# A change to a kernel

A Trainium2 kernel in raw Bass. Each change is traced through the code before it is run; then its result is given, and at the end why.

## The inputs

From the reference program:

~~~python
D_MODEL = 1024
BATCH = 1
SEQ = 256
DEPTH = 2
GRID_W = 64
HEAD_DIM = 64
NORM_EPS = 1e-6
RW_HEADS = 8
RW_DIM = RW_HEADS * HEAD_DIM
DECAY_RANK = 64
ICLR_RANK = 64
GATE_RANK = 128
RWKV_GN_EPS = 64e-5
RW_IN = 3 * RW_DIM + DECAY_RANK + ICLR_RANK + GATE_RANK
ATT_HEADS = 8
ATT_KV_HEADS = 2
ATT_DIM = ATT_HEADS * HEAD_DIM
ATT_KV_DIM = ATT_KV_HEADS * HEAD_DIM
ATT_IN = ATT_DIM + 2 * ATT_KV_DIM
Q_BLOCK = 128
ROPE_THETA = 10000.0
E_IN = RW_IN + ATT_IN
GLA_HEADS = 4
GLA_DK = D_MODEL // 2
GLA_DV = D_MODEL
GLA_DKH = GLA_DK // GLA_HEADS
GLA_DVH = GLA_DV // GLA_HEADS
GLA_GATE_RANK = 16
GLA_GATE_NORM = 16.0
GLA_CHUNK = 64
O_IN = 2 * GLA_DK + GLA_DV + GLA_GATE_RANK + GLA_DV
D_FF = 2816
N_EXPERTS = 8
TOP_K = 2
D_FF_EXPERT = 3584
MOE_BLOCK = 128
N_EVEN = (DEPTH + 1) // 2
N_ODD = DEPTH // 2
kernel_name = 'hybrid_rwkv7_gqa_gla_moe_encoder'
~~~

The reference program's inputs, by name, type and shape:

~~~text
x: float32 [1, 256, 1024]
e_norm1: float32 [1, 1024]
e_w_in: float32 [1, 1024, 2560]
e_shift_mu: float32 [1, 1792]
e_w0_f: float32 [1, 512]
e_w_up_f: float32 [1, 64, 512]
e_w0_b: float32 [1, 512]
e_w_up_b: float32 [1, 64, 512]
e_a0_f: float32 [1, 512]
e_a_up_f: float32 [1, 64, 512]
e_a0_b: float32 [1, 512]
e_a_up_b: float32 [1, 64, 512]
e_g_up: float32 [1, 128, 512]
e_k_k: float32 [1, 512]
e_k_a: float32 [1, 512]
e_r_k: float32 [1, 512]
e_gn_w: float32 [1, 512]
e_gn_b: float32 [1, 512]
e_q_norm: float32 [1, 64]
e_k_norm: float32 [1, 64]
e_w_out: float32 [1, 1024, 1024]
e_norm2: float32 [1, 1024]
e_ffn_gate: float32 [1, 1024, 2816]
e_ffn_up: float32 [1, 1024, 2816]
e_ffn_down: float32 [1, 2816, 1024]
o_norm1: float32 [1, 1024]
o_w_in: float32 [1, 1024, 3088]
o_gate_up_f: float32 [1, 16, 512]
o_gate_bias_f: float32 [1, 512]
o_gate_up_b: float32 [1, 16, 512]
o_gate_bias_b: float32 [1, 512]
o_out_norm: float32 [1, 256]
o_w_out: float32 [1, 1024, 1024]
o_norm2: float32 [1, 1024]
o_router: float32 [1, 1024, 8]
o_exp_gate: float32 [1, 8, 1024, 3584]
o_exp_up: float32 [1, 8, 1024, 3584]
o_exp_down: float32 [1, 8, 3584, 1024]
~~~

## The kernel

This version passes the check below. Parts that the changes do not touch are left out, as marked.

~~~python
import concourse.bass as bass
from concourse import mybir
from contextlib import ExitStack
import numpy as np
D, S = 1024, 256
P = 128
KT = D // P
TT = S // P
HD = 64
RW = 512
RT = RW // P
C = 64
NCH = S // C
RW_IN = 3 * RW + 64 + 64 + 128
ATT = 512
FF = 2816
FT = FF // P
E = 8
FE = 3584
FET = FE // P
CAP = 96
PASSES = -(-S // CAP)
GH = 4
GRANK = 16
RING = 4
GROUP = 3
# ... lines 27 to 30 left out
G_IN0 = 0
N_IN0 = 7
G_OUT0 = G_IN0 + N_IN0
N_OUT0 = 3
G_FFN = G_OUT0 + N_OUT0
G_IN1 = G_FFN + FT
N_IN1 = 8
G_OUT1 = G_IN1 + N_IN1
N_OUT1 = 3
G_MOE = G_OUT1 + N_OUT1
LEVELS = [1, 2, 4, 8, 16, 32]
def layout(parts):
    at, out = 0, {}
# ... lines 44 to 47 left out
CONST, N_CONST = layout(
# ... lines 49 to 57 left out
SMALL, N_SMALL = layout(
    [("up_f", RW), ("up_b", RW), ("g_up", RW), ("router", KT * E), ("w_gd", KT * GRANK)]
)
A_, R_, B_, K_ = 0, 2048, 4096, 6144
V_, GATE_, BONUS_, TEMP_ = 8192, 9216, 10240, 11264
# ... lines 63 to 68 left out
T_OUT0 = T_IN0 + 20
T_IN1 = T_OUT0 + KT
T_OUT1 = T_IN1 + 24
def program(nc, io):
    f32, i32, u32, f32r = mybir.dt.float32, mybir.dt.int32, mybir.dt.uint32, mybir.dt.float32r
# ... lines 74 to 76 left out
    mul, add, sub = ALU.mult, ALU.add, ALU.subtract
    ctx = ExitStack()
    def sb(name, shape, dt=f32):
        return ctx.enter_context(nc.sbuf_tensor(name, shape, dt))
    def sem(name):
        return ctx.enter_context(nc.semaphore(name))
    with ctx:
        ring = sb("ring", [P, RING, GROUP * D])
        xT = sb("xT", [P, KT, S])
        xn = sb("xn", [P, KT, S])
        const = sb("const", [P, N_CONST])
        param = sb("param", [P, N_PARAM])
        small = sb("small", [P, N_SMALL])
        rstd = sb("rstd", [P, S])
        scratch = nc.alloc_sbuf_tensor_at("scratch", [P, N_SCRATCH], f32, offset=TOP - 4 * N_SCRATCH)
        psum = ctx.enter_context(nc.psum_tensor("bank", [P, 8, 512], f32))
        ps = [psum[:, i] for i in range(8)]
        def cst(name):
            a, b = CONST[name]
            return const[:, a:b]
        def par(name, i=0):
            a = PARAM[name][0] + i
            return param[:, a:a + 1]
# ... lines 100 to 102 left out
        def area(at, *shape):
            n = int(np.prod(shape))
            v = scratch[:, at:at + n]
            if len(shape) == 1:
                return v
            names = "abcde"[:len(shape)]
            return v.rearrange(f"p ({' '.join(names)}) -> p {' '.join(names)}", **dict(zip(names, shape)))
        def two(b, n=2):
            return ps[b][:, :].rearrange("p (a b) -> p a b", a=n)
        def parts(name, at, shape):
            return tuple(nc.alloc_sbuf_tensor_at(f"{name}_{part}", [P] + shape, f32r, offset=TOP - 4 * (N_SCRATCH - a))
                         for part, a in zip(("high", "low"), at))
# ... lines 115 to 120 left out
        def split_product(out, left, right, start, stop, **flags):
            nc.tensor.matmul(out, left[0], right[0], start=start, stop=False, **flags)
            nc.tensor.matmul(out, left[0], right[1], start=False, stop=False, **flags)
            return nc.tensor.matmul(out, left[1], right[0], start=False, stop=stop, **flags)
# ... lines 125 to 129 left out
        tile_done = sem("tile_done")
        x_high_ready, x_split_ready = sem("x_high_ready"), sem("x_split_ready")
        dve_order, act_order = sem("dve_order"), sem("act_order")
        squares_ready, sum_ready, rstd_ready, xn_ready = (sem(n) for n in ("squares_ready", "sum_ready", "rstd_ready", "xn_ready"))
        dve_steps, act_steps = [0], [0]
        def dve_then(dve, instruction):
            instruction.then_inc(dve_order, 1)
            dve_steps[0] += 1
            dve.wait_ge(dve_order, dve_steps[0])
        def act_then(act, instruction):
            instruction.then_inc(act_order, 1)
            act_steps[0] += 1
            act.wait_ge(act_order, act_steps[0])
# ... lines 143 to 155 left out
        def load_ahead(sp, first, last):
            for g in range(first + RING, last + RING):
                load_group(sp, g, stream[g])
        def piece(v, slot, n):
            return v[:, slot, n * D:(n + 1) * D]
        def tile_parts(g, n):
            return tuple(piece(v, g % 2, n).rearrange("p (k n) -> p k n", k=KT) for v in w_split)
        def tile_pair(g):
            return tuple(v[:, g % 2, 0:2 * D].rearrange("p (k m n) -> p k m n", k=KT, m=2) for v in w_split)
        def split_high(act, g, free=None):
            act.wait_ge(slot_loaded[g % RING], 16 * (g // RING + 1))
            if free:
# ... lines 168 to 175 stand in the diff
                    dve.wait_ge(back_high, g + 1)
                last = low_part(piece(w_split[1], g % 2, n), piece(ring, g % RING, n), piece(w_split[0], g % 2, n))
                if n:
                    last.then_inc(back_split if n == 2 else front_split, 1)
        def tile_ready(pe, g, n):
            pe.wait_ge(back_split if n == 2 else front_split, g + 1)
        def x_high(act, src, pairs=range(4), ready=None):
            for j in pairs:
                if ready:
                    ready(j)
                high_part(x_split[0][:, 2 * j:2 * j + 2], src[:, 2 * j:2 * j + 2]).then_inc(x_high_ready, 1)
        def x_low(dve, m, src, pairs=range(4), before=0):
            for i, j in enumerate(pairs):
                dve.wait_ge(x_high_ready, 4 * m + before + i + 1)
                two_tiles = slice(2 * j, 2 * j + 2)
                low_part(x_split[1][:, two_tiles], src[:, two_tiles], x_split[0][:, two_tiles]).then_inc(x_split_ready, 1)
        def x_parts(k):
            return tuple(v[:, k] for v in x_split)
# ... lines 194 to 230 left out
        gate, bonus = area(GATE_, RT, S), area(BONUS_, RT, S)
# ... lines 232 to 238 left out
        v_tok, mix = sb("v_tok", [P, TT, P]), sb("mix", [P, 2, 14])
        shift_sums = [area(BONUS_ + 8, 2, S), area(TEMP_ + 2560, 2, S)]
        yT = xn
        probs = xn[:, 0:4].rearrange("p (u q) s -> p u q s", u=2)
        def slot_area(i, at, *shape):
            v = ring[:, i, at:at + int(np.prod(shape))]
            if len(shape) == 1:
                return v
            names = "abc"[:len(shape)]
            return v.rearrange(f"p ({' '.join(names)}) -> p {' '.join(names)}", **dict(zip(names, shape)))
# ... lines 249 to 255 left out
        factor = cols[:, 2].rearrange("p d t c -> p (d t c)")[:, 0:24].rearrange("p (s d t) -> p s d t", s=3, d=2)
# ... lines 257 to 262 left out
        def halves(v, n):
            return v[:, 2 * n:2 * n + 2]
# ... lines 265 to 279 left out
        with nc.Block(no_gpsimd_drain=True) as block:
            @block.sync
            def _(sp):
                for t in range(TT):
                    sp.dma_start(x_tok[:, t], io["x"][t * P:(t + 1) * P, :]).then_inc(x_loaded, 16)
                first = CONST["cos"][0]
                sp.dma_start(const[:, 0:first], io["const"][:, 0:first]).then_inc(consts_loaded, 16)
                sp.dma_start(param[:, :], io["param"]).then_inc(consts_loaded, 16)
                for g in range(N_IN0):
                    load_group(sp, g, stream[g])
                    if g == 1:
                        sp.dma_start(const[:, first:], io["const"][:, first:]).then_inc(rest_loaded, 16)
                        sp.dma_start(small[:, :], io["small"]).then_inc(rest_loaded, 16)
# ... lines 293 to 367 left out
                    nc.tensor.matmul(ps[4 + n][:, 0:b - a], cst("headsum"), sq_qk[:, a:b], start=True, stop=True).then_inc(qk_sum_ready, 1)
# ... lines 369 to 394 left out
                            last = nc.tensor.matmul(ps[bank][:, :], cst("headsum"), halves(kk_sq, n), start=True, stop=True)
# ... lines 396 to 410 left out
                    nc.tensor.matmul(ps[n][:, :], cst("headsum"), halves(bonus, n), start=True, stop=True).then_inc(bonus_sum, 1)
# ... lines 412 to 542 left out
            def _(dve):
# ... lines 544 to 678 left out
                for n in range(2):
                    dve.wait_ge(bonus_sum, n + 1)
                    dve_then(dve, nc.vector.tensor_tensor(halves(bonus, n), two(n), halves(v_in, n), mul))
        def tile8(at):
            return area(at, 8, C)
        slots = []
        for q in range(2):
            at = TEMP_ + q * 8 * 512
# ... lines 687 to 694 stand in the diff
                 "y_taken", "s_ready", "state_ready")
        (grams_ready, grams_taken_dve, grams_taken_act, w_ready, w_copied, u_ready, u_copied, y_ready, y_taken, s_ready,
         state_ready) = (sem(n) for n in names)
        level_done = [sem(f"level_done{q}") for q in range(2)]
        zx_ready = [sem(f"zx_ready{q}") for q in range(2)]
        step_ready = [sem(f"step_ready{q}") for q in range(2)]
        steps_set = sem("steps_set")
        def both(name):
            return cst(name).rearrange("p (d n) -> p d n", d=2).unsqueeze(2).to_broadcast([P, 2, RT, C])
        def dirs(v):
            return v.rearrange("p (d t) n -> p d t n", d=2)
        def bank8(b):
            return ps[b][:, :].rearrange("p (a n) -> p a n", n=C)
        def gram_groups(s):
            return 8 * min(s, 2) + 7 * max(s - 2, 0)
        def act_groups(s):
            return 4 * min(s, 2) + 3 * max(s - 2, 0)
        def turned_v(s, p, d, t):
            if s < 2:
                return slots[s]["Vt"][p, RT * d + t]
            return slots[NCH - 1 - s]["Vt"][p, RT * (1 - d) + t]
# ... lines 716 to 726 stand in the diff
                    c = s if d == 0 else NCH - 1 - s
                    return v[HD * h:HD * (h + 1), d, t, c * C:(c + 1) * C]
                def v_chunk(s, d, t, h):
                    c = s if d == 0 else NCH - 1 - s
                    return v_in[HD * h:HD * (h + 1), t, c * C:(c + 1) * C]
                def grams(s):
                    a_and_r = area(A_, 2, 2, RT, S)
                    def wait_for_bank(dve_count, act_count):
                        if s % 2:
                            if dve_count:
                                pe.wait_ge(grams_taken_dve, 4 * (s - 1) + dve_count)
                            if act_count:
                                pe.wait_ge(grams_taken_act, act_groups(s - 1) + act_count)
# ... lines 740 to 744 left out
                    for bank, left, dve_count, act_count in ((1, B, (2, 2), 1), (3, K, (3, 4), 0)):
                        for d in range(2):
                            wait_for_bank(dve_count[d], act_count)
                            c = s if d == 0 else NCH - 1 - s
                            for t in range(RT):
                                for h in range(2):
                                    rows = slice(HD * h, HD * (h + 1))
# ... lines 752 to 761 left out
                def rows(n, d, h):
                    h = (h + n * d) % 2
                    return slice(HD * h, HD * (h + 1))
                def level(n, q):
                    step, zx, end = slots[q]["steps"][n], slots[q]["ZX"], n == len(LEVELS) - 1
# ... lines 767 to 786 left out
                def recur(s):
# ... lines 788 to 795 left out
                        last = nc.tensor.matmul(bank8(2)[p, j], o["AK"][p, j], turned_v(s, p, d, t), start=(s == 0), stop=True)
# ... lines 797 to 800 left out
                        last = nc.tensor.matmul(bank8(3)[p, j], o["ZX"][p, j, C:], W[p, j], start=True, stop=True)
# ... lines 802 to 806 left out
                            nc.tensor.matmul(bank8(1)[p, j], o["Bt"][p, j], U[p, j], start=True, stop=False)
                            last = nc.tensor.matmul(bank8(1)[p, j], o["Kt"][p, j], turned_v(s, p, d, t), start=False, stop=True)
                        last.then_inc(s_ready, 1)
                    if s:
                        pe.wait_ge(y_taken, s)
# ... lines 812 to 815 left out
                        nc.tensor.matmul(bank8(0)[p, j], U[p, j], o["RB"][p, j], start=(s == 0), stop=False)
                        last = nc.tensor.matmul(bank8(0)[p, j], turned_v(s, p, d, t), o["RK"][p, j], start=False, stop=True)
                    last.then_inc(y_ready, 1)
                for s in range(0, NCH, 2):
                    if s:
                        pe.wait_ge(y_taken, s)
                        pe.wait_ge(state_ready, s)
                    grams(s)
                    grams(s + 1)
# ... lines 825 to 1015 stand in the diff
                    for m in range(2):
                        for k in range(KT):
                            if first and m == 0 and k % 2 == 0:
                                pe.wait_ge(x_split_ready, 4 * 2 + k // 2 + 1)
                            last = split_product(ps[PAIR_BANK[j % 4]][:, m * S:(m + 1) * S], (w[0][:, k, m], w[1][:, k, m]),
                                                 (x_gain[0][:, k], x_gain[1][:, k]), k == 0, k == KT - 1)
                        if first and m == 0:
                            norm_sum(pe, 1, squares1)
                    last.then_inc(pair_done, 1)
                def down(t, j, end=False):
                    w = tile_parts(G_FFN + j, 2)
                    pe.wait_ge(back_split, t + (G_FFN + 1))
                    pe.wait_ge(hidden_ready, t + 1)
# ... lines 1029 to 1044 left out
                for j, (kind, first, _) in enumerate(fills):
# ... lines 1046 to 1065 left out
                    else:
                        for i in range(first, first + (1 if kind == "q" else 2)):
# ... lines 1068 to 1073 left out
                            last.then_inc(tile_done, 1)
                    if j == 1:
# ... lines 1076 to 1078 left out
                        last.then_inc(scale_turned, 1)
                    if 1 <= j <= 4:
                        pe.wait_ge(low1_copied, 1)
                        pe.wait_ge(gates_loaded, 16)
                        if j >= 3:
                            pe.wait_ge(z_copied, 2 * (j - 2))
                        d, n = (j - 1) // 2, (j - 1) % 2
                        for h in (2 * n, 2 * n + 1):
                            last = nc.tensor.matmul(ps[5 + n][:, (h % 2) * S:(h % 2 + 1) * S],
                                                    gate_up[:, d * RW + h * P:d * RW + (h + 1) * P], low1[0:GRANK, :], start=True, stop=True)
# ... lines 1089 to 1095 stand in the diff
                def pair_high(j, i=0):
                    g = G_FFN + j
                    act.wait_ge(slot_loaded[g % RING], i * 16 + 16 * (g // RING + 1))
                    for n in range(2):
                        high_part(piece(w_split[0], g % 2, n), piece(ring, g % RING, n)).then_inc(front_high, 1)
                def down_high(j):
                    g = G_FFN + j
                    high_part(piece(w_split[0], g % 2, 2), piece(ring, g % RING, 2)).then_inc(back_high, 1)
                def hidden(t, j):
                    act.wait_ge(scaled_ready, t + 1)
                    nc.scalar.activation(silu_f[:, j % 2], scaled_f[:, j % 2, 0], ACT.Silu).then_inc(silu_ready, 1)
                    act.wait_ge(product_done, t + 1)
                    high_part(hidden_split[0][:, j % 2], hidden_f[:, j % 2]).then_inc(hidden_high, 1)
                act.wait_ge(tile_done, T_OUT0 + 2 * GROUP)
# ... lines 1110 to 1137 left out
                def z_copy(m):
                    d, n = m // 2, m % 2
                    act.wait_ge(z_ready, m + 1)
                    for h in (2 * n, 2 * n + 1):
                        nc.scalar.activation(G[:, d, h], ps[5 + n][:, (h % 2) * S:(h % 2 + 1) * S], ACT.Identity,
                                             bias=par("bias_b" if d else "bias_f", h)).then_inc(z_copied, 1)
                split = 2
                for j, (kind, first, i) in enumerate(fills):
# ... lines 1146 to 1149 left out
                    if kind == "v":
                        act.wait_ge(tile_done, T_IN1 + end)
                        for t in range(TT):
                            last = nc.scalar.activation(v1[:, t, i * S:(i + 1) * S], ps[j % 4][:, t * S:(t + 1) * S], ACT.Copy,
                                                        scale=token_scale[:, t:t + 1])
                        last.then_inc(v1_copied, 1)
                    elif kind == "gate":
                        act.wait_ge(proj1_copied, 7 + i)
# ... lines 1158 to 1160 left out
                    if j == 6:
                        act.wait_ge(abs_ready, 1)
                        act_then(act, nc.scalar.activation(run8, run8, ACT.Exp))
                        nc.scalar.activation(run8, run8, ACT.Ln, bias=par("one")).then_inc(log_ready, 1)
                    if j == 9:
                        act.wait_ge(run1_ready, 3)
                        for out, src, s in ((Q1[:, 0], run1[:, 0], GS), (K1[:, 0], run1[:, 0], -GS), (Q1[:, 1], G[:, 1], -GS),
                                            (K1[:, 1], G[:, 1], GS)):
                            nc.scalar.activation(flat(out), flat(src), ACT.Exp, scale=s).then_inc(scales1_ready, 1)
# ... lines 1170 to 1176 stand in the diff
                add_out(dve, 1, tile_done, T_OUT0 + 4)
                gained_low(dve, 1, "e_norm2", x_gain, 8)
                add_out(dve, 2, tile_done, T_OUT0 + 6)
                def pair_low(t, j):
                    g = G_FFN + j
                    for n in range(2):
                        dve.wait_ge(front_high, t * 2 + (2 * G_FFN + n + 1))
                        last = low_part(piece(w_split[1], g % 2, n), piece(ring, g % RING, n), piece(w_split[0], g % 2, n))
                    last.then_inc(front_split, 1)
                def down_low(t, j):
                    g = G_FFN + j
                    dve.wait_ge(back_high, t + (G_FFN + 1))
                    low_part(piece(w_split[1], g % 2, 2), piece(ring, g % RING, 2), piece(w_split[0], g % 2, 2)).then_inc(back_split, 1)
                def hidden(t, j):
                    dve.wait_ge(pair_done, t + 1)
# ... lines 1192 to 1294 left out
        with nc.Block(no_gpsimd_drain=True) as block:
# ... lines 1296 to 1662 left out
                    nc.vector.tensor_tensor(place[:, t, experts], cst("slots").unsqueeze(1).to_broadcast([P, n, CAP]),
                                            rank_p[:, t, experts].unsqueeze(2).to_broadcast([P, n, CAP]), ALU.is_equal).then_inc(placed, 1)
# ... lines 1665 to 1727 left out
        with nc.Block(no_gpsimd_drain=True) as block:
            @block.sync
            def _(sp):
                load_ahead(sp, G_OUT1, G_MOE)
                load_front(sp, RING, G_MOE + RING, G_MOE + 1)
                load_front(sp, RING + 1, G_MOE + RING + 1, G_MOE + 2)
                load_back(sp, RING, G_MOE + RING, G_MOE + 1)
                all_passes(sp, moe_loads)
# ... lines 1736 to 1752 left out
                nc.tensor.matmul(ps[5][:, 0:E], cst("before"), chosen[:, 0], start=True, stop=True)
                nc.tensor.matmul(ps[5][:, E:2 * E], cst("ones"), chosen[:, 0], start=True, stop=False)
                nc.tensor.matmul(ps[5][:, E:2 * E], cst("before"), chosen[:, 1], start=False, stop=True)
# ... lines 1756 to 1760 left out
            def _(act):
                split_high(act, G_OUT1 + 1)
                split_high(act, G_OUT1 + 2, T_OUT1 + 3)
                act.wait_ge(tile_done, T_OUT1 + 2 * GROUP)
                for n in range(2):
                    front_high_part(act, G_MOE, n, 0)
                back_high_part(act, G_MOE, 0)
                for n in range(4):
                    act.wait_ge(res_turned, n + 1)
                    act_then(act, nc.scalar.activation(x_res[:, n % 2, (n // 2) * 512:(n // 2 + 1) * 512], ps[n][:, :], ACT.Copy))
                for t in range(TT):
                    act_then(act, nc.scalar.activation(token_sq, x_res[:, t], ACT.Square, accum_out=token_rstd[:, 0, t:t + 1]))
                act_then(act, nc.scalar.activation(token_rstd[:, 1], token_rstd[:, 0], ACT.Ln, scale=1.0 / D, bias=par("eps")))
                nc.scalar.activation(token_rstd[:, 1], token_rstd[:, 1], ACT.Exp, scale=-0.5).then_inc(token_rstd_ready, 1)
                act.wait_ge(gap_ready, 1)
                nc.scalar.activation(gap[:, 1], gap[:, 0], ACT.Exp).then_inc(gap_exp, 1)
                for n in range(2):
                    front_high_part(act, G_MOE + 1, n, 0)
                all_passes(act, moe_activations)
# ... lines 1780 to 1829 left out
        with nc.Block(no_gpsimd_drain=True) as block:
            @block.sync
            def _(sp):
                for t in range(TT):
                    sp.dma_start(io["out"][t * P:(t + 1) * P, :], x_res[:, t]).then_inc(stored, 16)
                sp.wait_ge(stored, 32)
# ... lines 1836 to 1902 left out
    small = np.zeros((P, N_SMALL), np.float32)
# ... lines 1904 to 1932 left out
    io = {n: nc.dram_tensor(f"in_{n}", a.shape, mybir.dt.float32, kind="ExternalInput").ap() for n, a in arrays.items()}
# ... lines 1934 to 1937 left out
~~~

## The check

Each version is built for the chip and then run in the instruction-level simulator with its race detector on. The run must end, and the outputs must be finite and agree with the reference within bounds. A version can fail by a data race, a semaphore race, a deadlock, NaN or inf, wrong values, a read of memory that it has not written, or a refusal by the build. The simulator fills memory that was never written with NaN and refuses most reads of bytes that still belong to an earlier tile.

## Change 1, to the kernel above

~~~diff
--- before.py
+++ after.py
@@ -168,8 +168,8 @@
                 act.wait_ge(tile_done, free)
             for n in range(GROUP):
                 high_part(piece(w_split[0], g % 2, n), piece(ring, g % RING, n)).then_inc(back_high if n == 2 else front_high, 1)
-        def split_low(dve, g):
-            for n in range(GROUP):
+        def split_low(dve, g, pieces=range(GROUP)):
+            for n in pieces:
                 if n < 2:
                     dve.wait_ge(front_high, 2 * g + n + 1)
                 else:
@@ -687,8 +687,8 @@
             slots.append({n: tile8(at + 512 * j) for j, n in enumerate(("AK", "RB", "RK", "Bt", "Kt", "Vt"))})
             slots[q]["ZX"] = area(at + 6 * 512, 8, 2 * C)
             slots[q]["steps"] = [tile8(TEMP_ + 8192 + 512 * (2 * n + q)) for n in range(len(LEVELS))]
-        state = [tile8(TEMP_ + 14336), tile8(TEMP_ + 14848)]
-        W, U = tile8(TEMP_ + 15360), tile8(TEMP_ + 15872)
+        state = [slot_area(2, at, 8, C) for at in (0, 512)]
+        W, U = slot_area(2, 1024, 8, C), slot_area(2, 1536, 8, C)
         yA = yT[:, 0:RT]
         SYSTEMS = [(d, t, h) for d in range(2) for t in range(RT) for h in range(2)]
         names = ("grams_ready", "grams_taken_dve", "grams_taken_act", "w_ready", "w_copied", "u_ready", "u_copied", "y_ready",
@@ -716,11 +716,66 @@
         def side_by_side(b):
             return ps[b][:, :].rearrange("p (t x n) -> p t x n", t=RT, x=2)
         eye = cst("ident64").unsqueeze(1).to_broadcast([P, 8, C])
+        y_sq, y_rstd = area(A_, RT, S), area(R_, RT, S)
+        (mean_ready, centred, var_ready, y_rstd_ready, gated) = (
+            sem(n) for n in ("mean_ready", "centred", "var_ready", "y_rstd_ready", "gated"))
+        out_added = sem("out_added")
+        def project_out(pe, first_group, first_tile, m):
+            for j in range(KT):
+                g, n = first_group + j // GROUP, j % GROUP
+                if n != 1:
+                    tile_ready(pe, g, n)
+                w = tile_parts(g, n)
+                for k in range(KT):
+                    if j == 0 and k % 2 == 0:
+                        pe.wait_ge(x_split_ready, 4 * m + k // 2 + 1)
+                    last = split_product(ps[j // 2][:, (j % 2) * S:(j % 2 + 1) * S], (w[0][:, k], w[1][:, k]), x_parts(k), k == 0, k == KT - 1)
+                last.then_inc(tile_done, 1)
+        def add_out(dve, j, added, count):
+            dve.wait_ge(added, count)
+            x = xT[:, 2 * j:2 * j + 2]
+            nc.vector.tensor_tensor(x, x, two(j), add).then_inc(out_added, 1)
+        PAIR_BANK = [4, 5, 6, 7]
+        squares1 = area(0, KT, S)
+        silu_f, hidden_f, scaled_f = area(2048, 2, S), area(2048 + 2 * S, 2, S), area(10240, 2, 2, S)
+        x_gain = parts("x_gain", (6144, 8192), [KT, S])
+        both_rstd = rstd[:, :].unsqueeze(1).to_broadcast([P, 2, S])
+        hidden_split = parts("hidden", (4096, 4096 + 2 * S), [2, S])
+        (acc_zero, pair_done, scaled_ready, silu_ready, product_done, hidden_high, hidden_ready, down_done, acc_done) = (
+            sem(n) for n in ("acc_zero", "pair_done", "scaled_ready", "silu_ready", "product_done", "hidden_high", "hidden_ready", "down_done",
+                             "acc_done"))
+        q1, k1 = area(0, GH, S), area(1024, GH, S)
+        v1 = area(2048, TT, D)
+        swish = area(4096, KT, S)
+        G = area(6144, 2, GH, S)
+        run1 = area(8192, 2, GH, S)
+        squares2 = area(10240, KT, S)
+        reset1, low1 = area(12288, GH * S), area(13312, S)
+        down_gain, token_scale = area(14336, KT * GRANK), area(14336 + KT * GRANK, TT)
+        gate_up = small[0:GRANK, 0:2 * RW]
+        (gates_loaded, low1_ready, proj1_copied, v1_copied, low1_copied, z_ready, z_copied, scale_turned, down_gain_ready) = (
+            sem(n) for n in ("gates_loaded", "low1_ready", "proj1_copied", "v1_copied", "low1_copied", "z_ready", "z_copied", "scale_turned",
+                             "down_gain_ready"))
+        Q1, K1 = area(10240, 2, GH, S), area(12288, 2, GH, S)
+        G8, run8 = area(6144, 2 * GH * S), area(8192, 2 * GH * S)
+        GS = 1.0 / 16
+        abs_ready, log_ready, run1_ready, scales1_ready, qk1_ready = (
+            sem(n) for n in ("abs_ready", "log_ready", "run1_ready", "scales1_ready", "qk1_ready"))
+        fills = []
+        for i in range(4):
+            fills += [("v", 3 * i, i), ("q", 3 * i + 2, i)]
+        fills += [("k", 12 + 2 * i, i) for i in range(2)] + [("gate", 16 + 2 * i, i) for i in range(4)]
+        def out1_fill(j):
+            return (v1_copied, j // 2 + 1) if j in (0, 2, 4, 6) else (proj1_copied, {1: 1, 3: 2, 5: 3, 7: 4, 8: 5, 9: 6}[j])
         with nc.Block(no_gpsimd_drain=True) as block:
             @block.sync
             def _(sp):
                 for g in range(G_OUT0, G_OUT0 + N_OUT0):
                     load_group(sp, g, stream[g])
+                sp.wait_ge(y_taken, NCH)
+                load_ahead(sp, G_IN0 + N_IN0 - 1, G_FFN + FT)
+                sp.dma_start(gate_up, io["gate_up"]).then_inc(gates_loaded, 16)
+                load_ahead(sp, G_FFN + FT, G_OUT1)
             @block.tensor
             def _(pe):
                 def chunk(v, s, d, t, h):
@@ -825,191 +880,39 @@
                     levels(s)
                     recur(s)
                     recur(s + 1)
-            @block.scalar
-            def _(act):
-                for s in range(0, NCH, 2):
-                    for q in range(2):
-                        o = slots[q]
-                        nc.scalar.activation(o["ZX"][:, :, C:], eye, ACT.Copy)
-                        for n, (name, bank) in enumerate((("MT", 1), ("Bt", 5), ("Kt", 6), ("Vt", 7))):
-                            if name == "Vt" and s + q >= 2:
-                                continue
-                            act.wait_ge(grams_ready, gram_groups(s + q) + bank + 1)
-                            if name == "MT":
-                                act.wait_ge(grams_ready, gram_groups(s + q) + 3)
-                                for d in range(2):
-                                    last = nc.scalar.activation(o["ZX"][:, RT * d:RT * (d + 1), 0:C], side_by_side(1 + d)[:, :, 0], ACT.Copy)
-                            else:
-                                last = nc.scalar.activation(o[name], bank8(bank), ACT.Copy)
-                            last.then_inc(grams_taken_act, 1)
-                    for n in range(len(LEVELS)):
-                        for q in range(2):
-                            zx = slots[q]["ZX"].rearrange("p (d t) n -> p d t n", d=2)
-                            src = psum[:, 4 * q:4 * q + 2].rearrange("p d (t n) -> p d t n", n=2 * C)
-                            a = C if n == len(LEVELS) - 1 else 0
-                            act.wait_ge(level_done[q], len(LEVELS) * (s // 2) + n + 1)
-                            nc.scalar.activation(zx[:, :, :, a:], src[:, :, :, a:], ACT.Copy).then_inc(zx_ready[q], 1)
-                    for r in (s, s + 1):
-                        act.wait_ge(w_ready, r + 1)
-                        nc.scalar.activation(W, bank8(2), ACT.Copy).then_inc(w_copied, 1)
-                        act.wait_ge(u_ready, r + 1)
-                        nc.scalar.activation(U, bank8(3), ACT.Copy).then_inc(u_copied, 1)
-            @block.vector
-            def _(dve):
-                def y_out(s):
-                    dve.wait_ge(y_ready, s + 1)
-                    for d, c in ((0, s), (1, NCH - 1 - s)):
-                        out, src = yA[:, :, c * C:(c + 1) * C], bank8(0)[:, RT * d:RT * (d + 1)]
-                        if s < 2:
-                            last = nc.vector.tensor_copy(out, src)
-                        else:
-                            last = nc.vector.tensor_tensor(out, out, src, add)
-                    last.then_inc(y_taken, 1)
-                def unit_steps(n):
-                    for q in range(2):
-                        nc.vector.tensor_copy(slots[q]["steps"][n], eye).then_inc(steps_set, 1)
-                def set_step(n, q, src):
-                    return nc.vector.copy_predicated(dirs(slots[q]["steps"][n]), both(f"level{LEVELS[n]}").bitcast(u32), src)
-                unit_steps(0)
-                for s in range(0, NCH, 2):
-                    for q in range(2):
-                        o = slots[q]
-                        base = gram_groups(s + q)
-                        dve.wait_ge(grams_ready, base + 1)
-                        if s == 0:
-                            dve.wait_ge(steps_set, q + 1)
-                        set_step(0, q, dirs(bank8(0))).then_inc(step_ready[q], 1)
-                        dve.wait_ge(step_ready[q], len(LEVELS) * (s // 2) + 1)
-                        nc.vector.memset(area(TEMP_ + 16384, 1), 0.0).then_inc(grams_taken_dve, 1)
-                        def masked(name, bank, x, mask, d):
-                            m = cst(mask)[:, d * C:(d + 1) * C].unsqueeze(1).to_broadcast([P, RT, C])
-                            return nc.vector.tensor_tensor(o[name][:, RT * d:RT * (d + 1)], side_by_side(bank + d)[:, :, x], m, mul)
-                        dve.wait_ge(grams_taken_act, act_groups(s + q) + 1)
-                        for d in range(2):
-                            last = masked("RB", 1, 1, "read", d)
-                        last.then_inc(grams_taken_dve, 1)
-                        for d in range(2):
-                            dve.wait_ge(grams_ready, base + 4 + d)
-                            masked("AK", 3, 0, "strict", d)
-                            masked("RK", 3, 1, "read", d).then_inc(grams_taken_dve, 1)
-                    if s == 0:
-                        unit_steps(1)
-                    for n in range(1, len(LEVELS)):
-                        for q in range(2):
-                            dve.wait_ge(level_done[q], len(LEVELS) * (s // 2) + n)
-                            if s == 0:
-                                dve.wait_ge(steps_set, 2 * n + q + 1)
-                            set_step(n, q, psum[:, 4 * q + 2:4 * q + 4, 0:RT * C].rearrange("p d (t n) -> p d t n", n=C))\
-                                .then_inc(step_ready[q], 1)
-                        if s == 0 and n < len(LEVELS) - 1:
-                            unit_steps(n + 1)
-                    for r in (s, s + 1):
-                        if r < NCH - 1:
-                            dve.wait_ge(s_ready, r + 1)
-                            scale = factor[:, r].rearrange("p d t -> p (d t)").unsqueeze(2).to_broadcast([P, 8, C])
-                            new = state[(r + 1) % 2]
-                            if r == 0:
-                                nc.vector.tensor_tensor(new, bank8(1), scale, mul).then_inc(state_ready, 1)
-                            else:
-                                dve_then(dve, nc.vector.tensor_tensor(new, bank8(1), state[r % 2], add))
-                                nc.vector.tensor_tensor(new, new, scale, mul).then_inc(state_ready, 1)
-                        y_out(r)
-        y_sq, y_rstd = area(A_, RT, S), area(R_, RT, S)
-        (mean_ready, centred, var_ready, y_rstd_ready, gated) = (
-            sem(n) for n in ("mean_ready", "centred", "var_ready", "y_rstd_ready", "gated"))
-        with nc.Block(no_gpsimd_drain=True) as block:
-            @block.tensor
-            def _(pe):
-                for n in range(2):
-                    nc.tensor.matmul(ps[n][:, :], cst("headsum"), halves(yA, n), start=True, stop=True).then_inc(mean_ready, 1)
-                for n in range(2):
-                    pe.wait_ge(centred, n + 1)
-                    nc.tensor.matmul(ps[2 + n][:, :], cst("headsum"), halves(y_sq, n), start=True, stop=True).then_inc(var_ready, 1)
-            @block.scalar
-            def _(act):
-                split_high(act, G_OUT0)
-                x_high(act, yT, (2, 3))
-                for n in range(2):
-                    act.wait_ge(var_ready, n + 1)
-                    act_then(act, nc.scalar.activation(halves(y_rstd, n), two(2 + n), ACT.Ln, scale=1.0 / HD, bias=par("gn_eps")))
-                for n in range(2):
-                    nc.scalar.activation(halves(y_rstd, n), halves(y_rstd, n), ACT.Exp, scale=-0.5).then_inc(y_rstd_ready, 1)
-                x_high(act, yT, (0, 1), lambda j: act.wait_ge(gated, j + 1))
-            @block.vector
-            def _(dve):
-                for n in range(2):
-                    dve.wait_ge(mean_ready, n + 1)
-                    dve_then(dve, nc.vector.scalar_tensor_tensor(halves(yA, n), two(n), -1.0 / HD, halves(yA, n), mul, add))
-                    nc.vector.tensor_tensor(halves(y_sq, n), halves(yA, n), halves(yA, n), mul).then_inc(centred, 1)
-                split_low(dve, G_OUT0)
-                x_low(dve, 1, yT, (2, 3))
-                for n in range(2):
-                    dve.wait_ge(y_rstd_ready, n + 1)
-                    y = halves(yA, n)
-                    dve_then(dve, nc.vector.tensor_tensor(y, y, halves(y_rstd, n), mul))
-                    for i in (2 * n, 2 * n + 1):
-                        dve_then(dve, nc.vector.tensor_scalar(yA[:, i], yA[:, i], par("gn_w", i), par("gn_b", i), mul, add))
-                    dve_then(dve, nc.vector.tensor_tensor(y, y, halves(bonus, n), add))
-                    nc.vector.tensor_tensor(y, y, halves(gate, n), mul).then_inc(gated, 1)
-                for n in range(2):
-                    x_low(dve, 1, yT, (n,), 2 + n)
-        out_added = sem("out_added")
-        def project_out(pe, first_group, first_tile, m):
-            for j in range(KT):
-                g, n = first_group + j // GROUP, j % GROUP
-                if n != 1:
-                    tile_ready(pe, g, n)
-                w = tile_parts(g, n)
-                for k in range(KT):
-                    if j == 0 and k % 2 == 0:
-                        pe.wait_ge(x_split_ready, 4 * m + k // 2 + 1)
-                    last = split_product(ps[j // 2][:, (j % 2) * S:(j % 2 + 1) * S], (w[0][:, k], w[1][:, k]), x_parts(k), k == 0, k == KT - 1)
-                last.then_inc(tile_done, 1)
-        def add_out(dve, j, added, count):
-            dve.wait_ge(added, count)
-            x = xT[:, 2 * j:2 * j + 2]
-            nc.vector.tensor_tensor(x, x, two(j), add).then_inc(out_added, 1)
-        PAIR_BANK = [4, 5, 6, 7]
-        squares1 = area(0, KT, S)
-        silu_f, hidden_f, scaled_f = area(2048, 2, S), area(2048 + 2 * S, 2, S), area(10240, 2, 2, S)
-        x_gain = parts("x_gain", (6144, 8192), [KT, S])
-        both_rstd = rstd[:, :].unsqueeze(1).to_broadcast([P, 2, S])
-        hidden_split = parts("hidden", (4096, 4096 + 2 * S), [2, S])
-        (acc_zero, pair_done, scaled_ready, silu_ready, product_done, hidden_high, hidden_ready, down_done, acc_done) = (
-            sem(n) for n in ("acc_zero", "pair_done", "scaled_ready", "silu_ready", "product_done", "hidden_high", "hidden_ready", "down_done",
-                             "acc_done"))
-        q1, k1 = area(0, GH, S), area(1024, GH, S)
-        v1 = area(2048, TT, D)
-        swish = area(4096, KT, S)
-        G = area(6144, 2, GH, S)
-        run1 = area(8192, 2, GH, S)
-        squares2 = area(10240, KT, S)
-        reset1, low1 = area(12288, GH * S), area(13312, S)
-        down_gain, token_scale = area(14336, KT * GRANK), area(14336 + KT * GRANK, TT)
-        gate_up = small[0:GRANK, 0:2 * RW]
-        (gates_loaded, low1_ready, proj1_copied, v1_copied, low1_copied, z_ready, z_copied, scale_turned, down_gain_ready) = (
-            sem(n) for n in ("gates_loaded", "low1_ready", "proj1_copied", "v1_copied", "low1_copied", "z_ready", "z_copied", "scale_turned",
-                             "down_gain_ready"))
-        Q1, K1 = area(10240, 2, GH, S), area(12288, 2, GH, S)
-        G8, run8 = area(6144, 2 * GH * S), area(8192, 2 * GH * S)
-        GS = 1.0 / 16
-        abs_ready, log_ready, run1_ready, scales1_ready, qk1_ready = (
-            sem(n) for n in ("abs_ready", "log_ready", "run1_ready", "scales1_ready", "qk1_ready"))
-        fills = []
-        for i in range(4):
-            fills += [("v", 3 * i, i), ("q", 3 * i + 2, i)]
-        fills += [("k", 12 + 2 * i, i) for i in range(2)] + [("gate", 16 + 2 * i, i) for i in range(4)]
-        def out1_fill(j):
-            return (v1_copied, j // 2 + 1) if j in (0, 2, 4, 6) else (proj1_copied, {1: 1, 3: 2, 5: 3, 7: 4, 8: 5, 9: 6}[j])
-        with nc.Block(no_gpsimd_drain=True) as block:
-            @block.sync
-            def _(sp):
-                load_ahead(sp, G_IN0 + N_IN0 - 1, G_FFN + FT)
-                sp.dma_start(gate_up, io["gate_up"]).then_inc(gates_loaded, 16)
-                load_ahead(sp, G_FFN + FT, G_OUT1)
-            @block.tensor
-            def _(pe):
-                project_out(pe, G_OUT0, T_OUT0, 1)
+                for n in range(2):
+                    if n == 0:
+                        pe.wait_ge(y_taken, NCH)
+                    nc.tensor.matmul(ps[4 + n][:, :], cst("headsum"), halves(yA, n), start=True, stop=True).then_inc(mean_ready, 1)
+                def out0_rows(j, rows, first, last):
+                    g, n = G_OUT0 + j // GROUP, j % GROUP
+                    w = tile_parts(g, n)
+                    for k in rows:
+                        done = split_product(ps[j // 2][:, (j % 2) * S:(j % 2 + 1) * S], (w[0][:, k], w[1][:, k]), x_parts(k),
+                                             first and k == rows[0], last and k == rows[-1], skip_group_check=True)
+                    if last:
+                        done.then_inc(tile_done, 1)
+                nc.tensor.matmul(ps[0][:, :], v_tok[:, 0], const[:, 0:2 * S], start=True, stop=True)
+                ATT_ROWS, RW_ROWS, EARLY = range(RT, KT), range(RT), GROUP
+                for j in range(EARLY):
+                    if j != 1:
+                        tile_ready(pe, G_OUT0, j)
+                    for rows in (range(4, 6), range(6, 8)) if j == 0 else (ATT_ROWS,):
+                        if j == 0:
+                            pe.wait_ge(x_split_ready, 4 + rows[0] // 2 - 1)
+                        out0_rows(j, rows, rows[0] == 4 and j == 2, False)
+                    if j < 2:
+                        pe.wait_ge(centred, j + 1)
+                        nc.tensor.matmul(ps[6 + j][:, :], cst("headsum"), halves(y_sq, j), start=True, stop=True).then_inc(var_ready, 1)
+                for j in range(EARLY):
+                    for rows in (range(0, 2), range(2, 4)) if j == 0 else (RW_ROWS,):
+                        if j == 0:
+                            pe.wait_ge(x_split_ready, 4 + rows[0] // 2 + 3)
+                        out0_rows(j, rows, False, rows[-1] == 3)
+                for j in range(EARLY, KT):
+                    if j % GROUP != 1:
+                        tile_ready(pe, G_OUT0 + j // GROUP, j % GROUP)
+                    out0_rows(j, range(KT), True, True)
                 def pair(t, j, first=False):
                     w = tile_pair(G_FFN + j)
                     pe.wait_ge(front_split, t + (G_FFN + 1))
@@ -1089,7 +992,43 @@
                         last.then_inc(z_ready, 1)
             @block.scalar
             def _(act):
-                split_high(act, G_OUT0 + 1)
+                for s in range(0, NCH, 2):
+                    for q in range(2):
+                        o = slots[q]
+                        nc.scalar.activation(o["ZX"][:, :, C:], eye, ACT.Copy)
+                        for n, (name, bank) in enumerate((("MT", 1), ("Bt", 5), ("Kt", 6), ("Vt", 7))):
+                            if name == "Vt" and s + q >= 2:
+                                continue
+                            act.wait_ge(grams_ready, gram_groups(s + q) + bank + 1)
+                            if name == "MT":
+                                act.wait_ge(grams_ready, gram_groups(s + q) + 3)
+                                for d in range(2):
+                                    last = nc.scalar.activation(o["ZX"][:, RT * d:RT * (d + 1), 0:C], side_by_side(1 + d)[:, :, 0], ACT.Copy)
+                            else:
+                                last = nc.scalar.activation(o[name], bank8(bank), ACT.Copy)
+                            last.then_inc(grams_taken_act, 1)
+                    for n in range(len(LEVELS)):
+                        for q in range(2):
+                            zx = slots[q]["ZX"].rearrange("p (d t) n -> p d t n", d=2)
+                            src = psum[:, 4 * q:4 * q + 2].rearrange("p d (t n) -> p d t n", n=2 * C)
+                            a = C if n == len(LEVELS) - 1 else 0
+                            act.wait_ge(level_done[q], len(LEVELS) * (s // 2) + n + 1)
+                            nc.scalar.activation(zx[:, :, :, a:], src[:, :, :, a:], ACT.Copy).then_inc(zx_ready[q], 1)
+                    for r in (s, s + 1):
+                        act.wait_ge(w_ready, r + 1)
+                        nc.scalar.activation(W, bank8(2), ACT.Copy).then_inc(w_copied, 1)
+                        act.wait_ge(u_ready, r + 1)
+                        nc.scalar.activation(U, bank8(3), ACT.Copy).then_inc(u_copied, 1)
+                        if r >= 2:
+                            split_high(act, G_OUT0 + r - 2)
+                act.wait_ge(y_ready, NCH)
+                x_high(act, yT, (2, 3))
+                for n in range(2):
+                    act.wait_ge(var_ready, n + 1)
+                    act_then(act, nc.scalar.activation(halves(y_rstd, n), two(6 + n), ACT.Ln, scale=1.0 / HD, bias=par("gn_eps")))
+                for n in range(2):
+                    nc.scalar.activation(halves(y_rstd, n), halves(y_rstd, n), ACT.Exp, scale=-0.5).then_inc(y_rstd_ready, 1)
+                x_high(act, yT, (0, 1), lambda j: act.wait_ge(gated, j + 1))
                 gained_high(act, 0, "e_norm2", x_gain, squares1, 0)
                 split_high(act, G_OUT0 + 2, T_OUT0 + 3)
                 gained_high(act, 1, "e_norm2", x_gain, squares1, 0)
@@ -1170,7 +1109,94 @@
                         nc.scalar.activation(factor, factor, ACT.Exp, scale=GS).then_inc(scales1_ready, 1)
             @block.vector
             def _(dve):
-                split_low(dve, G_OUT0 + 1)
+                def y_out(s):
+                    dve.wait_ge(y_ready, s + 1)
+                    for d, c in ((0, s), (1, NCH - 1 - s)):
+                        out, src = yA[:, :, c * C:(c + 1) * C], bank8(0)[:, RT * d:RT * (d + 1)]
+                        if s < 2:
+                            last = nc.vector.tensor_copy(out, src)
+                        else:
+                            last = nc.vector.tensor_tensor(out, out, src, add)
+                    last.then_inc(y_taken, 1)
+                def unit_steps(n):
+                    for q in range(2):
+                        nc.vector.tensor_copy(slots[q]["steps"][n], eye).then_inc(steps_set, 1)
+                def set_step(n, q, src):
+                    return nc.vector.copy_predicated(dirs(slots[q]["steps"][n]), both(f"level{LEVELS[n]}").bitcast(u32), src)
+                unit_steps(0)
+                for s in range(0, NCH, 2):
+                    for q in range(2):
+                        o = slots[q]
+                        base = gram_groups(s + q)
+                        dve.wait_ge(grams_ready, base + 1)
+                        if s == 0:
+                            dve.wait_ge(steps_set, q + 1)
+                        set_step(0, q, dirs(bank8(0))).then_inc(step_ready[q], 1)
+                        dve.wait_ge(step_ready[q], len(LEVELS) * (s // 2) + 1)
+                        nc.vector.memset(area(TEMP_ + 16384, 1), 0.0).then_inc(grams_taken_dve, 1)
+                        def masked(name, bank, x, mask, d):
+                            m = cst(mask)[:, d * C:(d + 1) * C].unsqueeze(1).to_broadcast([P, RT, C])
+                            return nc.vector.tensor_tensor(o[name][:, RT * d:RT * (d + 1)], side_by_side(bank + d)[:, :, x], m, mul)
+                        dve.wait_ge(grams_taken_act, act_groups(s + q) + 1)
+                        for d in range(2):
+                            last = masked("RB", 1, 1, "read", d)
+                        last.then_inc(grams_taken_dve, 1)
+                        for d in range(2):
+                            dve.wait_ge(grams_ready, base + 4 + d)
+                            masked("AK", 3, 0, "strict", d)
+                            masked("RK", 3, 1, "read", d).then_inc(grams_taken_dve, 1)
+                    if s == 0:
+                        unit_steps(1)
+                    for n in range(1, len(LEVELS)):
+                        for q in range(2):
+                            dve.wait_ge(level_done[q], len(LEVELS) * (s // 2) + n)
+                            if s == 0:
+                                dve.wait_ge(steps_set, 2 * n + q + 1)
+                            set_step(n, q, psum[:, 4 * q + 2:4 * q + 4, 0:RT * C].rearrange("p d (t n) -> p d t n", n=C))\
+                                .then_inc(step_ready[q], 1)
+                        if s == 0 and n < len(LEVELS) - 1:
+                            unit_steps(n + 1)
+                    for r in (s, s + 1):
+                        if r < NCH - 1:
+                            dve.wait_ge(s_ready, r + 1)
+                            scale = factor[:, r].rearrange("p d t -> p (d t)").unsqueeze(2).to_broadcast([P, 8, C])
+                            new = state[(r + 1) % 2]
+                            if r == 0:
+                                nc.vector.tensor_tensor(new, bank8(1), scale, mul).then_inc(state_ready, 1)
+                            else:
+                                dve_then(dve, nc.vector.tensor_tensor(new, bank8(1), state[r % 2], add))
+                                nc.vector.tensor_tensor(new, new, scale, mul).then_inc(state_ready, 1)
+                        y_out(r)
+                        if r == 0:
+                            for i in range(RT):
+                                last = nc.vector.scalar_tensor_tensor(bonus[:, i], bonus[:, i], par("gn_b", i), gate[:, i], add, mul)
+                            dve_then(dve, last)
+                        if r == 1:
+                            nc.vector.memset(v_tok[:, :, :], 0.0)
+                            for i in range(RT):
+                                last = nc.vector.tensor_scalar(gate[:, i], gate[:, i], par("gn_w", i), None, mul)
+                            dve_then(dve, last)
+                        if r == 2:
+                            split_low(dve, G_OUT0)
+                x_low(dve, 1, yT, (2,))
+                for n in range(2):
+                    dve.wait_ge(mean_ready, n + 1)
+                    dve_then(dve, nc.vector.scalar_tensor_tensor(halves(yA, n), two(4 + n), -1.0 / HD, halves(yA, n), mul, add))
+                    nc.vector.tensor_tensor(halves(y_sq, n), halves(yA, n), halves(yA, n), mul).then_inc(centred, 1)
+                    if n == 0:
+                        x_low(dve, 1, yT, (3,), 1)
+                for n in range(2):
+                    last = nc.vector.tensor_tensor(halves(yA, n), halves(yA, n), halves(gate, n), mul)
+                dve_then(dve, last)
+                split_low(dve, G_OUT0 + 1, (0,))
+                for n in range(2):
+                    dve.wait_ge(y_rstd_ready, n + 1)
+                    y = halves(yA, n)
+                    dve_then(dve, nc.vector.tensor_tensor(y, y, halves(y_rstd, n), mul))
+                    nc.vector.tensor_tensor(y, y, halves(bonus, n), add).then_inc(gated, 1)
+                for n in range(2):
+                    x_low(dve, 1, yT, (n,), 2 + n)
+                split_low(dve, G_OUT0 + 1, (1, 2))
                 add_out(dve, 0, tile_done, T_OUT0 + 2)
                 gained_low(dve, 0, "e_norm2", x_gain, 8)
                 split_low(dve, G_OUT0 + 2)
~~~

### Trace

1. Hunks in order.
   - `split_low` gains `pieces`.
   - `state`, `W`, `U` move from scratch TEMP_+14336..16383 to ring slot 2, words 0..2047.
   - Definitions move upward. `project_out` has no remaining caller in the new block. SP waits `y_taken` at NCH, then prefetches.
   - PE gets the mean matmuls on banks 4/5, a zero matmul on bank 0, `out0_rows` on banks 0..3 and the variance matmuls on banks 6/7.
   - ACT gets the recurrence, `split_high` of groups 7 and 8 inside it, `x_high`, and Ln/Exp from banks 6/7.
   - DVE gets the recurrence, folded `bonus` and `gate`, a `v_tok` memset, and the split `split_low`. Three blocks become one, so two barriers vanish.

2. Does ring slot 2 hold live data? G_OUT0 is 7, and groups 7, 8, 9 go to slots 3, 0, 1. Group 6 used slot 2 and was consumed before this block. The next writer is group 10: `load_ahead(sp, 6, ...)` starts at 6+4=10, slot 2. SP first runs `sp.wait_ge(y_taken, NCH)`. The fourth `y_taken` follows `y_ready` 4, so PE has finished reading U and state. DVE's last read of state (r=2) sits under `dve_then`. W and U were written by ACT before PE read them. The range is closed against the load. Size 4·512=2048 of 3072 words fits.

3. Could `cols`/`factor` (definition left out) live in slot 2? `factor` is rewritten by ACT in the GLA part (`activation(factor, factor, ACT.Exp, scale=GS)`), while the ring streams weights. That use fits a place outside the ring.

4. Early weight splitting. The offset of `w_split` is not printed. At r=2, ACT writes high parts of group 7 (half 1) after `u_ready` 3. At r=3 it writes group 8 (half 0) after `u_ready` 4. Areas still read at r=2 include the q0 and q1 slots, 11264..19455. The steps area 19456..25599 is dead, since both last levels completed. 25600..27647 was just vacated. ZX of q1 (18432..19455) is last read by the matmul before `u_ready` 4. The layer-1 scratch reaches past 14464, so the 16384 words of both splits would start above that. With `x_split` below `w_split` this fits, but the unseen offsets leave some doubt. `x_high` waits `y_ready` NCH, after every slot read by PE.

5. Split counts. Group 7: `front_high` 15, 16 and `back_high` 8; DVE waits `2*7+n+1` and 8. PE `tile_ready` for group 7 wants 8, and groups 0..7 give 8. Group 8: `split_low(..., (0,))` increments nothing, and `(1, 2)` gives `front_split` 9 and `back_split` 9. Group 9's high part overwrites half 1 only after `tile_done` T_OUT0+3, when tiles 0..2 are finished. The counts agree.

6. Deadlock in the recurrence? At r=2 DVE issues state and `y_out(2)` before `split_low(dve, G_OUT0)`, so PE has `state_ready` 3 and `y_taken` 3 for recur(3). ACT copies W and U of r=2 before splitting, and it needs only `slot_loaded[3]` at 32, which SP supplies. Nothing loops back.

7. Activation counts. After m=0 both x semaphores stand at 4.
   - ACT raises `x_high_ready` to 5, 6.
   - DVE `x_low` of pair 2 waits 5; pair 3 with before=1 waits 6; pairs 0 and 1 wait 7 and 8.
   - PE wants 4+4//2-1=5, then 6, then 4+0+3=7, then 8. All match in pair order.

   PE issues the means first. DVE takes `mean_ready` 1, raises `centred` 1 and then pair 3. PE uses pair 3, then `centred` 1, tile 1, `centred` 2. ACT then gets `var_ready` 2. No cycle.

8. PSUM accumulation in bank 0. Tiles 0 and 1 are both open in the two halves. The Trainium skill's PSUM page says a start clears the whole bank's bits, so two starts would lose a sum. Here `matmul(ps[0][:, :], v_tok[:, 0], const[:, 0:2 * S], start=True...)` writes zeros on 128 partitions × 512 columns and sets the bits. Tiles 0 and 1 then never start, because `rows[0] == 4 and j == 2` is false. Tile 2 starts bank 1 at k=4 and finishes before tile 3 starts bank 1, whose start clears bits but not data. Banks 2 and 3 hold whole tiles in sequence. For j=0, rows 0..1 pass last=False and rows 2..3 last=True; the others end on row 3. One `tile_done` comes per tile.

9. Is the zero operand written? `memset(v_tok[:, :, :], 0.0)` at r==1 precedes `dve_then`, and PE waits `y_taken` 4. `const` is loaded in an earlier block, so it is finite. [128,128] against 512 fp32 columns fits one bank.

10. Bank reuse across the vanished barriers. Bank 0 is read by `y_out(3)`; `y_taken` 4 precedes the zero matmul. Bank 1 was last read for `state_ready`. Banks 2 and 3 are covered by `w_copied` and `u_copied` (PE's waits are among the omitted recur lines), and ACT's wait for `y_ready` leads into the x chain in any case. Banks 4 and 5 were copied under `zx_ready`, and banks 6 and 7 were read under `step_ready`. Ln reads bank 6 while PE writes 7 or 0/1. Pair work on banks 4..7 comes after x_split 8, which follows `gated` and therefore both Ln reads.

11. Algebra. Old: (yc·rstd·w + b + bonus)·gate. New: bonus=(bonus+b)·gate at r=0, gate=gate·w at r=1, then yc·gate·rstd+bonus. Equal, and bonus reads the old gate. The r=0 and r=1 results are closed by `dve_then`. The variance is taken before the gate multiply: `y_sq` is computed from `yA` first, and the in-place write comes later. Its RAW successor waits through `dve_then`. The two halves do not overlap.

12. Scratch overlap after merging. `squares1` (0..2047) covers `y_sq`, but ACT reaches it after `gated` 2, hence after both variance matmuls. `x_gain` high covers 6144..8191, old K data whose gram reads are done. `x_gain` low covers `v_in` and `gate`; DVE's reads of `gate` are closed by `dve_then`, and PE's of `v_in` precede `y_ready`. `scaled_f` covers `bonus`, last read before `gated`. `gate_up` overwrites `up_f`/`up_b`, used in earlier blocks.

13. Python names. `for rows in ...` in the PE body rebinds the helper `rows(n, d, h)` that `level` presumably calls. The loop runs only after the last `levels(s)`, so `level` still saw the function. `out0_rows` takes `rows` as a parameter. No printed later line calls the helper.

14. Weighing. No printed line gives a failure; counts, banks and arithmetic close. The riskiest new access is the split into `w_split` while recur(3) still reads the slots. Its placement after the U copy is what appears to close it, with the offsets unseen. The zero-seeded bank 0 is closed by the `v_tok` matmul. The forecast is a pass.

Verdict before the run: it passes the check (chance of passing: 82 in 100).

### Result

The version passed the check. It also gave the right result on a Trainium2 chip.

## Why change 1 passed

A near version failed with a data race:

~~~text
RaceCondition: Single-core race (core 0)
READ(xn) without proper synchronization with prior op WRITE(xn) which is DVE instruction #250, but this READ is only synchronized with DVE instructions through #249.
Prior Instruction I-4856 : DVE TensorTensor out=[dt.float32@xn_set:[[2048, 128], [1, 512]]] in=[dt.float32@xn_set:[[2048, 128], [1, 512]], dt.float32@scratch_49_set+9216:[[31744, 128], [1, 512]]] op=AluOpType.mult 
Current Instruction I-4865 : DVE TensorTensor wait:S[y_rstd_ready]>=1 out=[dt.float32@xn_set:[[2048, 128], [1, 512]]] in=[dt.float32@xn_set:[[2048, 128], [1, 512]], dt.float32@scratch_49_set+2048:[[31744, 128], [1, 512]]] op=AluOpType.mult  update:S[dve_order]++1
~~~

From that version to this one (the hunks that bear on the fault; 4 others are left out):

~~~diff
--- before.py
+++ after.py
@@ -1185,6 +1187,7 @@
                         x_low(dve, 1, yT, (3,), 1)
                 for n in range(2):
-                    nc.vector.tensor_tensor(halves(yA, n), halves(yA, n), halves(gate, n), mul)
-                split_low(dve, G_OUT0 + 1)
+                    last = nc.vector.tensor_tensor(halves(yA, n), halves(yA, n), halves(gate, n), mul)
+                dve_then(dve, last)
+                split_low(dve, G_OUT0 + 1, (0,))
                 for n in range(2):
                     dve.wait_ge(y_rstd_ready, n + 1)
~~~

The easiest place to break is the in-place chain on `yA`. The gate multiply writes each half of `yA`, which lies in `xn`, and the later `y_rstd` multiply on the same engine reads it back.

The near version's message names that pair. I-4856 multiplies `xn` by `scratch_49_set+9216` (`GATE_`). I-4865 waits only on `y_rstd_ready`>=1 and multiplies the same 512 words by `+2048` (`R_`). The read was ordered after DVE #249 but not #250.

`y_rstd_ready` follows `centred` through PE and ACT, and `centred` precedes the gate multiply, so it cannot vouch for it. In the passing version `last = ...` and `dve_then(dve, last)` put a completion wait between the write and the read. The rule that such a read needs synchronization with the write comes from the message. The VectorE page agrees, but reports that one intervening DVE operation also removed the staleness it measured. `split_low` stood between the two in the near version, so staleness on a chip there is unproven (not run).

Bank 0 is the other risk. Tiles 0 and 1 are both open there. By the PSUM page, a start on tile 1 would clear tile 0's bits. The full-bank product with the zeroed `v_tok`, and `rows[0] == 4 and j == 2`, avoid that.

The trace in hindsight. The forecast was right. Step 11 decided it: "Its RAW successor waits through `dve_then`" closes exactly the pair the near version raced on, though step 14 ranked another access as riskiest. Step 8 soundly closed the bank 0 risk.

Step 2 is false in "DVE's last read of state (r=2) sits under `dve_then`". The last read is `tensor_tensor(new, new, scale, mul)`, which signals `state_ready`.

Steps 3 and 4 rested on unprinted placements of `cols`, `w_split` and `x_split`, and step 10 partly on left-out `recur` lines. The pass shows that no conflict arose from them in the simulator, and the separate chip run gave the right result.

To carry over. When an in-place vector chain is regrouped so that a multiply moves ahead of a wait on another engine's result, check that this wait descends from the moved write or from a later compute instruction of its engine; if it descends from an earlier instruction, the write needs a completion wait that covers it, or an explicit drain, before the next read.
